# A change to a kernel

A Trainium2 kernel in raw Bass. Each change is traced through the code before it is run; then its result is given, and at the end why.

## The inputs

From the reference program:

~~~python
D_MODEL = 1024
BATCH = 1
SEQ = 256
DEPTH = 1
N_MOD = 6
EPS = 1e-6
GM_CHUNK = 128
GM_HEAD = 128
GM_GROUPS = D_MODEL // GM_HEAD
GM_WIDTH = GM_GROUPS * GM_HEAD
SSM_INNER = 2 * D_MODEL
SSM_HEAD_DIM = 64
SSM_HEADS = SSM_INNER // SSM_HEAD_DIM
SSM_GROUPS = 8
SSM_STATE = 128
SSM_CONV = 4
SSM_CHUNK = 128
CONV_DIM = SSM_INNER + 2 * SSM_GROUPS * SSM_STATE
D_FF = 4 * D_MODEL
IN_SIZES = (GM_WIDTH, GM_WIDTH, SSM_INNER, CONV_DIM, SSM_HEADS, D_MODEL, D_MODEL)
IN_WIDTH = sum(IN_SIZES)
MOBA_HEAD_DIM = 64
MOBA_HEADS = (D_MODEL // 2) // MOBA_HEAD_DIM
MOBA_WIDTH = MOBA_HEADS * MOBA_HEAD_DIM
MOBA_BLOCK = 256
MOBA_TOPK = 3
Q_BLOCK = 128
GLA_HEADS = 4
GLA_VAL_DIM = (D_MODEL // 2) // GLA_HEADS
GLA_KEY_DIM = GLA_VAL_DIM // 2
GLA_VWIDTH = GLA_HEADS * GLA_VAL_DIM
GLA_KWIDTH = GLA_HEADS * GLA_KEY_DIM
GLA_GATE_RANK = 16
GLA_GATE_TAU = 16.0
GLA_CHUNK = 64
MIX_WIDTH = MOBA_WIDTH + GLA_VWIDTH
D_FF_2 = 256 * ((8 * D_MODEL // 3 + 255) // 256)
CONV_WIDTH = 3
def setup_inputs(seed=0):
    out = dict(first_inputs(seed))
    for name, value in second_inputs(seed + 1).items():
        if name != "x":
            out[name + "_2"] = value
    return out
def setup_inputs(seed=0):
    import zlib
    import numpy as np
    out = dict(_drawn_inputs(seed))
    spreads = {}
    factors = {'gm_norm_w': 8.0,
     'gm_bs': 3.605,
     'conv_b': 8.0,
     'd_skip': 5.008,
     'ssm_norm_w': 4.883,
     'attn_norm_g_2': 3.033,
     'b_gate_2': 2.853,
     'gla_norm_g_2': 6.55,
     'ffn_norm_g_2': 3.97,
     'conv_b_2': 4.075,
     'final_norm_g_2': 2.848}
    for name, (base, spread) in spreads.items():
        noise = np.random.default_rng([zlib.crc32(name.encode()), seed]).standard_normal(out[name].shape)
        drawn = base * np.exp(spread * noise) if base else spread * noise
        out[name] = jnp.asarray(drawn.astype(out[name].dtype))
    for name, factor in factors.items():
        out[name] = (out[name] * factor).astype(out[name].dtype)
    return out
~~~

## The kernel

This version passes the check below. Parts that the changes do not touch are left out, as marked.

~~~python
from contextlib import ExitStack, contextmanager
import concourse.bass as bass
from concourse import mybir
ALU = mybir.AluOpType
ACT = mybir.ActivationFunctionType
AX_X = mybir.AxisListType.X
F32 = mybir.dt.float32
F32R = mybir.dt.float32r
U32 = mybir.dt.uint32
P = 128
T = 256
TT = T // P
D = 1024
KT = D // P
EPS = 1e-6
NT = 4
SLOTS = 4
GROUPS_SGU = 8
HEADS = 32
SSD_GROUPS = 8
# ... lines 21 to 23 left out
GLA_HEADS = 4
# ... lines 25 to 34 left out
STAGES = [("v", 2, 1), ("u", 2, 1), ("xbc", 8, 1), ("zg", 8, 1), ("gm", 2, 1), ("ssm", 2, 2), ("out", 2, 1),
          ("ff1", 8, 1), ("ff2", 2, 4), ("in2", 6, 1), ("out2", 2, 1), ("up", 11, 1), ("down", 2, 3)]
GROUP, _g = {}, 0
for _name, _c, _n in STAGES:
    GROUP[_name] = _g
    _g += _c * _n
# ... lines 41 to 47 stand in the diff
FIRST_ORDER = [0, 1, 4, 5, 8, 9, 2, 3, 6, 7, 10, 11]
PE_MOD = 2
N_HALF = 6
# ... lines 51 to 77 left out
def two_blocks(nc, panels, x_t, cols_d, square_d, ws_t, bs_rows, wdt_d, wglr_d, wgu_d, rope_d, levels_d, neg_d, out):
    with ExitStack() as ctx:
        def at(name, kb, shape, dt=F32):
            return nc.alloc_sbuf_tensor_at(name, [P] + shape, dt, offset=16896 + int(kb * 1024))
        def sem(name):
            return ctx.enter_context(nc.semaphore(name))
# ... lines 84 to 87 left out
        xres = at("xres", 48, [KT, T])
        act_hi = at("act_hi", 56, [KT, T], F32R)
        act_lo = at("act_lo", 64, [KT, T], F32R)
# ... lines 91 to 125 left out
        gqk = at("gqk", 84, [4, T])
# ... lines 127 to 130 left out
        scores_t = at("scores_t", 104, [3, GLA_HEADS, P])
        glog = at("glog", 110, [2, T])
        glr_sb = nc.alloc_sbuf_tensor_at("glr_sb", [16, T], F32, offset=16896 + 112 * 1024)
# ... lines 134 to 136 left out
        rope_c = at("rope_c", 127, [2, NT, T])
        rope_s = at("rope_s", 164, [NT, T])
        og_stat = at("og_stat", 200.5, [2, GLA_HEADS * TT])
# ... lines 140 to 148 stand in the diff
        square = at("square", 178.25, [4, P])
        ones = at("ones", 180.25, [P])
        avg_d = at("avg_d", 180.75, [P])
# ... lines 152 to 156 left out
        zero8 = at("zero8", 182.6875, [8])
# ... lines 158 to 166 left out
        wglr = at("wglr", 191.5, [KT, 16])
        wglr_hi = at("wglr_hi", 192.5, [KT, 16], F32R)
        wglr_lo = at("wglr_lo", 193.5, [KT, 16], F32R)
# ... lines 170 to 174 left out
        stat = at("stat", 204.875, [4, TT])
        small = at("small", 204.5, [96])
        exp_a = at("exp_a", 205, [HEADS])
        junk = at("junk", 205.25, [16])
        upto, after, ident, turn = (square[:, i, :] for i in range(4))
        proj_ps = ctx.enter_context(nc.psum_tensor("proj_ps", [P, 2, NT * T], F32))
        aux = ctx.enter_context(nc.psum_tensor("aux", [P, 4, 512], F32))
# ... lines 182 to 186 left out
        used = sem("used")
        evac_act = sem("evac_act")
        evac_dve = sem("evac_dve")
        names = {
            "SP or GpSimd or ACT loads": "cols_in wdt_in early_in sgu_in late_in",
# ... lines 192 to 198 stand in the diff
            "SSD": "stg_ok upto_ok xw_ok cin_ok t_mm cb_mm seg_mm cum_mm st_mm y_mm xdt_ok cbm_ok m_ok y_ok "
                   "btok_ok decay_ok ecum_ok state_ok",
            "gated group norm": "silu_z sig_ok g_ok g2_ok gsq_ok gs_mm gs_ok grt_ok gdiag_ok grow_mm yb_f yb_h yb0_ok yb_ok",
            "mixers' sum": "mix_f mix_h mix_ok",
            "first MLP": "sq_ok ffhi_ok ff_ok",
            "GLA": "glr_mm glr_ok gate_mm gx_abs gx_exp gx_u gx_ln gx_inv lev_d lev_e lev_x lev_mm lev_ok "
# ... lines 205 to 208 left out
            "a register's wait was carried (read by nobody)": "settled",
        }
        S = {n: sem(n) for line in names.values() for n in line.split()}
        def col(name, k=0, n=1):
            return cols[:, COL[name] + k:COL[name] + k + n]
# ... lines 214 to 217 left out
        def _(sp):
# ... lines 219 to 222 left out
            def load_mod(half, rs):
                for r in rs:
                    for a in range(2):
                        dst = mod_first[:, half * KT + 2 * r:half * KT + 2 * r + 2, 512 * a:512 * a + 512]
# ... lines 227 to 234 left out
            def load_mod_pair(rg, first, par, s):
                free(rg, s)
                k, n = 2 * par + s // 2, 512 * (s % 2)
                pair = panels[bass.ds(first * SLOTS + (N_MOD_FIRST + k), 2, step=2 * SLOTS), :, n:n + 512]
# ... lines 239 to 278 left out
        def _(pool):
            step = Steps(pool, S["pool_step"])
# ... lines 281 to 356 left out
        def _(act):
            def split_hi(g, s, rg=None):
                rg = landed_group(g) if rg is None else rg
                act.wait_ge(landed[s], rg * 16 + 16)
                need(act, used, g * SLOTS + (s + 1 - SLOTS))
                nc.scalar.copy(w_hi[:, s, :], raw[:, s, :]).then_inc(hi_done, 1)
            def split_all(g, rg=None):
                for s in range(SLOTS):
                    split_hi(g, s, rg)
            def evac(dst, g, par, func=ACT.Copy):
                act.wait_ge(used, g * SLOTS + SLOTS)
                if not isinstance(g, int):
                    settle(act)
                src = proj_ps[:, par].rearrange("p (n t) -> p n t", n=dst.shape[1])
                if func == ACT.Copy:
                    return nc.scalar.copy(dst, src).then_inc(evac_act, 1)
                return nc.scalar.activation(dst, src, func).then_inc(evac_act, 1)
            def squares(ks, res=None, weight=None):
                for k in ks:
                    if res is None:
                        act.wait_ge(x_in[k // 4], 16)
                    else:
                        act.wait_ge(S["res_ok"], res + k + 1)
# ... lines 380 to 385 stand in the diff
                if src is None:
                    act.wait_ge(S["ms_mm"], n + 1)
                nc.scalar.activation(stat[:, 0], aux[:, 2, 0:TT] if src is None else src, ACT.Sqrt, bias=eps[:]
                                     ).then_inc(S["rt_done"], 1)
            def norm_hi(a, shift, beside, ks=range(KT)):
                for k in ks:
                    act.wait_ge(S["nrm_t"], KT * a + k + 1)
                    nc.scalar.activation(act_hi[:, k], tmp_a[:, k], ACT.Identity, bias=shift(k)).then_inc(S["nrm_hi"], 1)
                    beside(k)
            def ahead(g):
                return lambda k: split_hi(g, SLOTS - 1) if k == 3 else None
            act.wait_ge(S["cols_in"], 16)
            act.wait_ge(S["ready"], N_READY)
            nc.scalar.activation(silu_c[:], col("c", 0, 8), ACT.Silu).then_inc(S["c_ready"], 1)
            nc.scalar.activation(exp_a[:], col("a_log", 0, HEADS), ACT.Exp).then_inc(S["exp_a_ok"], 1)
            act.wait_ge(S["wdt_in"], 16)
            nc.scalar.copy(wdt_hi[:], wdt[:]).then_inc(S["narrow_hi_ok"], 1)
            squares(range(KT))
            act.wait_ge(S["ms_mm"], 1)
            nc.scalar.activation(flat(diag[:]), aux[:, 2, 0:T], ACT.Sqrt, bias=eps[:]).then_inc(S["rt_done"], 1)
# ... lines 406 to 426 left out
            nc.scalar.activation(small[:, 2:4], small[:, 0:2], ACT.Sqrt, bias=eps[:], scale=1.0 / D).then_inc(S["v_rt"], 1)
            split_hi(3, 2)
            split_hi(3, 3)
            act.wait_ge(used, 2 * N_HALF)
            nc.scalar.activation(u_sb[:, 0:4], aux[:, 2:4].rearrange("p a (n t) -> p (a n) t", n=2), ACT.Gelu_apprx_tanh
                                 ).then_inc(evac_act, 1)
            xbc0 = GROUP["xbc"]
            act.wait_ge(S["dt_abs"], 1)
            nc.scalar.activation(dts[:, 5], dts[:, 4], ACT.Exp, scale=-1.0).then_inc(S["dt_exp"], 1)
# ... lines 436 to 438 left out
            split_hi(xbc0, 1)
            act.wait_ge(S["dt_ok"], 1)
            nc.scalar.copy(a_hi[:], dts[:, 1]).then_inc(S["a_hi_ok"], 1)
            act.wait_ge(S["wend_mm"], 1)
            nc.scalar.activation(dts[:, 2, 0], aux[:, 1, 0:HEADS], ACT.Exp).then_inc(S["wend_ok"], 1)
            split_hi(xbc0, 2)
            split_hi(xbc0, 3)
            evac(u_sb[:, 4:8], GROUP["u"] + 1, 1, ACT.Gelu_apprx_tanh)
# ... lines 447 to 455 stand in the diff
            for c in range(8):
                for s in range(SLOTS - 1):
                    split_hi(GROUP["xbc"] + c + 1, s)
                    if c >= 1 and s == 1:
                        conv_silu(c - 1)
                if c == 0:
                    act.wait_ge(S["sgu_y"], 2)
                    nc.scalar.copy(ya_hi[:], u_sb[:]).then_inc(S["sgu_hi"], 1)
                act.wait_ge(used, (GROUP["xbc"] + c) * SLOTS + SLOTS)
# ... lines 465 to 470 left out
            nc.scalar.copy(ones_r[:], ones[:]).then_inc(S["sums_ok"], 1)
# ... lines 472 to 534 left out
            for j in range(2):
# ... lines 536 to 538 left out
                nc.scalar.copy(act_hi[:, 4 * j:4 * j + 4], zg[:, 16 + 4 * j:20 + 4 * j]).then_inc(S["mix_h"], 1)
# ... lines 540 to 548 left out
            def ff1_step(c, par):
                split_all(c + (GROUP["ff1"] + 1), c + (landed_group(GROUP["ff1"]) + 1))
                evac(relu_sb[:, par].rearrange("p (n t) -> p n t", n=NT), c + GROUP["ff1"], par, ACT.Relu)
                act.wait_ge(S["sq_ok"], c + 1)
                settle(act)
                nc.scalar.copy(ff_hi[:, bass.ds(c * NT, NT), :], sq_sb[:, par].rearrange("p (n t) -> p n t", n=NT)
                               ).then_inc(S["ffhi_ok"], 1)
            with act.Fori(0, 4) as i:
                ff1_step(i * 2, 0)
                ff1_step(i * 2 + 1, 1)
# ... lines 559 to 591 stand in the diff
            split_hi(i2 + 2, 1)
            act.wait_ge(S["gx_u"], 1)
            nc.scalar.activation(glog[:], gt[:, 2], ACT.Ln).then_inc(S["gx_ln"], 1)
            act.wait_ge(S["gx_ln"], 1)
            nc.scalar.activation(og2[:, 0:2], glog[:], ACT.Exp, scale=-1.0).then_inc(S["gx_inv"], 1)
            split_hi(i2 + 2, 2)
            split_hi(i2 + 2, 3)
            evac(q_sb[:], i2 + 1, 1)
# ... lines 600 to 609 left out
            def moba_exp(w):
                act.wait_ge(S["max_ok"], w + 1)
                n = 4 if w < 2 else 2
                for h in range(n):
                    part = prob[:, w, h * (512 // n):(h + 1) * (512 // n)]
                    last = nc.scalar.activation(part, part, ACT.Exp, bias=small[:, 32 + 4 * w + h:33 + 4 * w + h], scale=0.125,
# ... lines 616 to 620 left out
            def moba_high(half):
                act.wait_ge(S["ym_mm"], half + 1)
                nc.scalar.copy(flat(mix_hi[:, 4 + 2 * half:6 + 2 * half]), aux[:, 2 + half]).then_inc(S["ym_h"], 1)
            for w in range(2 * SLOTS):
# ... lines 625 to 632 left out
                if w == 1:
                    act.wait_ge(S["og_ms"], 1)
                    nc.scalar.activation(og_stat[:, 0], proj_ps[:, 0, 0:GLA_HEADS * TT], ACT.Sqrt, bias=eps[:]).then_inc(S["og_rt"], 1)
# ... lines 636 to 639 left out
                if w == 2:
                    act.wait_ge(S["gla_f"], 1)
                    nc.scalar.copy(mix_hi[:, 0:4], og[:]).then_inc(S["gla_h"], 1)
# ... lines 643 to 674 stand in the diff
                if j == 1:
                    root_table()
                squares(range(4 * j, 4 * j + 4), RES_DOWN)
            root(4)
        @block.vector
        def _(dve):
            step = Steps(dve, S["dve_step"])
            tt, ts, stt = nc.vector.tensor_tensor, nc.vector.tensor_scalar, nc.vector.scalar_tensor_tensor
            def split_lo(g, s):
                dve.wait_ge(hi_done, g * SLOTS + (s + 1))
                tt(out=w_lo[:, s, :], in0=raw[:, s, :], in1=w_hi[:, s, :].bitcast(F32), op=ALU.subtract).then_inc(taken, 1)
            def split_all(g):
                for s in range(SLOTS):
                    split_lo(g, s)
            def mod_panel(src, k, done, count, first=0):
                c_k = silu_c[:, k:k + 1]
                if k == first:
                    ts(out=mod_acc[:], in0=src, scalar1=c_k, scalar2=0.0, op0=ALU.mult, op1=ALU.add).then_inc(done, 1)
# ... lines 693 to 714 left out
            def inverse(n, dst):
                dve.wait_ge(S["rt_done"], n + 1)
                step(nc.vector.reciprocal(dst, stat[:, 0]))
            def broadcast(n, src, wait=True):
                tt(out=diag[:], in0=spread(ident, 1, TT), in1=spread(src, 2, P), op=ALU.mult).then_inc(S["rs_done"], 1)
                if wait:
                    dve.wait_ge(S["rs_mm"], n)
            rs_ps = aux[:, 3, 0:T]
            def norm_apply(a, scale, shift, beside, ks=range(KT), rs=rs_ps):
                for pair in ks[::2]:
                    for k in (pair, pair + 1):
                        stt(out=tmp_a[:, k], in0=xres[:, k], scalar=scale(k), in1=rs, op0=ALU.mult,
                            op1=ALU.mult).then_inc(S["nrm_t"], 1)
                    for k in (pair, pair + 1):
                        dve.wait_ge(S["nrm_hi"], KT * a + k + 1)
                        dve.wait_ge(S["nrm_t"], KT * a + k + 1)
                        stt(out=act_lo[:, k], in0=tmp_a[:, k], scalar=shift(k), in1=act_hi[:, k].bitcast(F32),
                            op0=ALU.add, op1=ALU.subtract).then_inc(S["nrm_lo"], 1)
# ... lines 733 to 738 stand in the diff
                step(stt(out=small_part, in0=small_part, scalar=-1.0, in1=inverse_u, op0=ALU.mult, op1=ALU.mult))
                step(tt(out=ln, in0=ln, in1=small_part, op=ALU.add))
            def add_residual(par, nts, gate=None, j=None):
                for nt in nts:
                    k = 4 * (par if j is None else j) + nt
                    src = proj_ps[:, par, nt * T:nt * T + T]
                    if gate is None:
                        last = tt(out=xres[:, k], in0=xres[:, k], in1=src, op=ALU.add)
                    else:
                        last = stt(out=xres[:, k], in0=src, scalar=modc[:, gate + k:gate + k + 1], in1=xres[:, k],
                                   op0=ALU.mult, op1=ALU.add)
                    last.then_inc(S["res_ok"], 1)
# ... lines 751 to 756 left out
            nc.vector.memset(zero8[:], 0.0).then_inc(S["ready"], 1)
# ... lines 758 to 822 left out
            tt(out=a_lo[:], in0=dts[:, 1], in1=a_hi[:].bitcast(F32), op=ALU.subtract).then_inc(S["a_parts_ok"], 1)
# ... lines 824 to 826 left out
            dve.wait_ge(evac_act, EVAC_XBC)
            for g in range(GROUPS_SGU):
                if g % 2 == 0:
                    dve.wait_ge(S["sgu_mm"], g // 2 + 1)
                last = stt(out=sgu_t[:, g].rearrange("p (c i) -> p c i", c=TT),
                           in0=aux[:, g // 2, (g % 2) * T:(g % 2) * T + T].rearrange("p (c i) -> p c i", c=TT),
                           scalar=col("gm_norm_w", g), in1=spread(bs_sb[:, g], 1, TT), op0=ALU.mult, op1=ALU.add)
# ... lines 834 to 840 stand in the diff
                    for nt in tiles:
                        out = acc[:, c % 2, nt, back:T]
                        if n == 0 and pair == 0:
                            dve.wait_ge(first_tap, c + 1)
                        elif n == 0:
# ... lines 846 to 852 stand in the diff
                earlier_taps(c, pair, conv_acc, 4, lambda k, j: col("conv_w", 4 * k + j), S["tap_act"], EVAC_XBC,
                             S["tap_dve"], S["conv_done"])
            for c in range(9):
# ... lines 856 to 859 left out
                if c == 0:
                    dve.wait_ge(S["sgu_hi"], 1)
                    dve.wait_ge(S["sgu_y"], 2)
                    tt(out=ya_lo[:], in0=u_sb[:], in1=ya_hi[:].bitcast(F32), op=ALU.subtract).then_inc(S["sgu_done"], 1)
# ... lines 864 to 914 left out
            for q in range(4):
                dve.wait_ge(S["grow_mm"], q + 1)
                for k in range(4 * q, 4 * q + 4):
                    last = stt(out=xbc[:, k], in0=xbc[:, k], scalar=col("ssm_norm_w", k),
# ... lines 919 to 948 left out
            dve.wait_ge(used, (GROUP["out"] + 2) * SLOTS)
            add_residual(1, (2, 3), 16)
            split_lo(GROUP["ff1"], 2)
            dve.wait_ge(S["res_ok"], RES_OUT + KT)
# ... lines 953 to 955 left out
            def ff1_step(c, par):
                split_all(c + (GROUP["ff1"] + 1))
                dve.wait_ge(evac_act, c + (EVAC_FF1 + 1))
                tt(out=sq_sb[:, par], in0=relu_sb[:, par], in1=relu_sb[:, par], op=ALU.mult).then_inc(S["sq_ok"], 1)
                dve.wait_ge(S["ffhi_ok"], c + 1)
                tt(out=ff_lo[:, bass.ds(c * NT, NT), :], in0=sq_sb[:, par].rearrange("p (n t) -> p n t", n=NT),
                   in1=ff_hi[:, bass.ds(c * NT, NT), :].bitcast(F32), op=ALU.subtract).then_inc(S["ff_ok"], 1)
# ... lines 963 to 965 left out
            step(tt(out=small[:, 88:96], in0=col("final_norm_w", 0, KT), in1=col("attn_g", 0, KT), op=ALU.mult))
            for g in range(4):
# ... lines 968 to 997 stand in the diff
                step(last)
            dve.wait_ge(S["gate_mm"], 1)
            for t in range(2):
# ... lines 1001 to 1006 stand in the diff
            dve.wait_ge(S["gx_exp"], 1)
            ts(out=gt[:, 2], in0=gt[:, 1], scalar1=1.0, scalar2=None, op0=ALU.add).then_inc(S["gx_u"], 1)
            split_lo(i2 + 2, 1)
# ... lines 1010 to 1013 left out
            step(stt(out=gt[:, 0], in0=og[:, 0:2], scalar=0.0, in1=glog[:], op0=ALU.min, op1=ALU.subtract))
# ... lines 1015 to 1017 left out
            for t in range(2):
                last = nc.vector.tensor_tensor_scan(out=glog[:, t], data0=gt[:, 1, t], data1=gt[:, 0, t], initial=0.0,
# ... lines 1020 to 1028 left out
            def level_pick(l):
# ... lines 1030 to 1037 left out
                for t in range(TT):
                    last = nc.vector.copy_predicated(
# ... lines 1040 to 1089 left out
            for w in range(2 * SLOTS):
                if w == 2:
                    dve.wait_ge(S["og_row"], 1)
                    step(tt(out=og[:], in0=og[:], in1=proj_ps[:, 0].rearrange("p (n t) -> p n t", n=GLA_HEADS), op=ALU.mult))
                    for h in range(GLA_HEADS):
                        last = stt(out=og[:, h], in0=og[:, h], scalar=col("gla_g", h), in1=gr_sb[:, h], op0=ALU.mult, op1=ALU.mult)
                    last.then_inc(S["gla_f"], 1)
                if w == 3:
                    dve.wait_ge(S["gla_f"], 1)
                    dve.wait_ge(S["gla_h"], 1)
                    tt(out=mix_lo[:, 0:4], in0=og[:], in1=mix_hi[:, 0:4].bitcast(F32), op=ALU.subtract).then_inc(S["gla_ok"], 1)
                if w < UNITS:
                    moba_max(w)
                split_lo(i2 + 6 + w // SLOTS, w % SLOTS)
                if w == 1:
                    dve.wait_ge(S["og_rt"], 1)
                    step(nc.vector.reciprocal(og_stat[:, 1], og_stat[:, 0]))
                    tt(out=og2[:].rearrange("p h (t i) -> p (h t) i", t=TT), in0=spread(ident, 1, GLA_HEADS * TT),
                       in1=spread(og_stat[:, 1], 2, P), op=ALU.mult).then_inc(S["og_diag"], 1)
                if w < UNITS:
                    moba_normalise(w)
# ... lines 1111 to 1129 stand in the diff
            def glu_low(c):
                dve.wait_ge(S["glu_h"], c + 1)
                part = slice(2 * c, 2 * c + 2)
                tt(out=glu_lo[:, part, :], in0=glu_sb[:, c % 2], in1=glu_hi[:, part, :].bitcast(F32),
# ... lines 1134 to 1149 stand in the diff
            add_residual(1, range(NT), j=0)
            for g in range(3, 5):
                split_all(GROUP["down"] + g + 1)
            dve.wait_ge(S["bank_done"], 4)
            add_residual(0, (0, 1), j=1)
            dve.wait_ge(used, (GROUP["down"] + 6) * SLOTS)
            add_residual(0, (2, 3), j=1)
            dve.wait_ge(S["res_ok"], RES_DOWN + KT)
            inverse(5, stat[:, 1])
            broadcast(5, stat[:, 1])
            for k in range(KT):
                last = stt(out=tmp_a[:, k], in0=xres[:, k], scalar=col("final_g", k), in1=rs_ps, op0=ALU.mult, op1=ALU.mult)
                if k % 2:
                    last.then_inc(S["fin_ok"], 1)
        @block.tensor
        def _(pe):
            mm = nc.tensor.matmul
            def panel(g, s, par, x_hi, x_lo, k0=0, first=False, last=False, rg=None, ks=2, release=1, acc=None, nts=range(NT)):
                rg = landed_group(g) if rg is None else rg
                pe.wait_ge(taken, rg * SLOTS + (s + 1))
                for nt in nts:
                    dst = (proj_ps[:, par] if acc is None else acc)[:, nt * T:nt * T + T]
                    for k in range(ks):
                        hi = w_hi[:, s, k * 512 + nt * P:k * 512 + nt * P + P]
                        lo = w_lo[:, s, k * 512 + nt * P:k * 512 + nt * P + P]
                        xh, xl = x_hi[:, k0 + k], x_lo[:, k0 + k]
                        mm(dst, hi, xh, start=first and k == 0 and nt % 2 == 0, stop=False, skip_group_check=True)
                        mm(dst, hi, xl, start=False, stop=False, skip_group_check=True)
                        ins = mm(dst, lo, xh, start=False, stop=last and k == ks - 1, skip_group_check=True)
                if release:
                    ins.then_inc(used, release)
                return ins
# ... lines 1182 to 1189 left out
            def keep_clock(n):
                for _ in range(n):
                    mm(aux[:, 0], ones[:], flat(square[:]), start=True, stop=True)
            def chunk(g, par, rg=None, x_ready=None):
                for s in range(SLOTS):
                    if x_ready:
                        pe.wait_ge(x_ready[0], x_ready[1] + 2 * s + 2)
                    panel(g, s, par, act_hi, act_lo, 2 * s, s == 0, s == SLOTS - 1, rg)
            def token_panel(g, s, par, k0, first=False, last=False):
                pe.wait_ge(taken, landed_group(g) * SLOTS + (s + 1))
                for t in range(TT):
                    dst = proj_ps[:, par, t * 512:t * 512 + 512]
# ... lines 1202 to 1208 left out
            def mean_square(n, ks, weighted=False):
                for k in ks:
                    for w, (sq, done, summed) in enumerate(((tmp_b, "sq_done", "sq_sum"), (tmp_a, "sqw_done", "sqw_sum"))[:1 + weighted]):
                        if k == 0:
                            pe.wait_ge(S[summed], 1 if w else n)
                        else:
                            pe.wait_ge(S[done], (0 if w else KT * n) + k + 1)
                        for t in range(TT):
                            ins = mm(aux[:, 2, w * TT + t:w * TT + t + 1], sq[:, k, t * P:t * P + P], avg_d[:, 0:1],
                                     start=k + w + t == 0, stop=k == KT - 1, skip_group_check=True)
                if KT - 1 in ks:
                    ins.then_inc(S["ms_mm"], 1)
            def row_of(n):
                pe.wait_ge(S["rs_done"], n)
                mm(aux[:, 3, 0:T], ones[:], flat(diag[:]), start=True, stop=True).then_inc(S["rs_mm"], 1)
# ... lines 1224 to 1250 left out
            def dt_part(ks):
                for k in ks:
                    for t in range(TT):
                        dst = aux[:, 0, t * HEADS:t * HEADS + HEADS]
# ... lines 1255 to 1303 left out
            def group_sum(g):
                last = isinstance(g, int) and g == SSD_GROUPS - 1
# ... lines 1306 to 1315 left out
            def ssd(g, par, mod, first=False, last=False):
                x_hi, x_lo = (ya_hi, ya_lo) if last else (act_hi, act_lo)
# ... lines 1318 to 1406 left out
            pe.wait_ge(S["res_ok"], RES_OUT + KT)
            with pe.Fori(0, 4) as i:
                for par in range(2):
                    c = i * 2 + par
                    pe.wait_ge(evac_act, c + (EVAC_FF1 - 1))
                    chunk(c + GROUP["ff1"], par, c + landed_group(GROUP["ff1"]), (S["nrm_lo"], KT))
            for j in range(2):
                pe.wait_ge(evac_act, EVAC_FF1 + 7 + j)
                for g in range(4 - j):
                    for s in range(SLOTS):
                        pe.wait_ge(S["ff_ok"], (8 * g + 2 * s) // 4 + 1)
                        panel(GROUP["ff2"] + 4 * j + g, s, j, ff_hi, ff_lo, 8 * g + 2 * s, g == 0 and s == 0, g == 3 and s == 3)
                        if (j, g, s) == (1, 1, 0):
# ... lines 1420 to 1442 stand in the diff
            for t in range(2):
# ... lines 1444 to 1450 stand in the diff
                else:
                    pe.wait_ge(S["lev_x"], l)
                if l >= 2:
                    pe.wait_ge(S["lev_ok"], l - 1)
                bank = 2 * (l % 2)
                for t in range(1 if l == 8 else TT):
                    for h in range(GLA_HEADS):
                        rows, pair = slice(64 * (h % 2), 64 * (h % 2) + 64), h // 2
                        if l == 0:
                            keys, queries = (gqk[rows, a + pair, t * P:t * P + P] for a in (2, 0))
                        elif l == 8:
                            keys, queries = (gx[rows, (l - 1) % 2, pair * T + a * P:pair * T + a * P + P] for a in (0, 1))
                        else:
                            keys = queries = gx[rows, (l - 1) % 2, pair * T + t * P:pair * T + t * P + P]
                        at_col = (2 * t + pair) * P
# ... lines 1466 to 1472 stand in the diff
            pe.wait_ge(evac_act, EVAC_IN2 + 3)
            for s in range(SLOTS):
                token_panel(i2 + 4, s, 0, 2 * s, s == 0, s == SLOTS - 1)
# ... lines 1476 to 1521 left out
            for w in range(2 * SLOTS):
# ... lines 1523 to 1536 left out
                if w == 0:
                    pe.wait_ge(evac_act, EVAC_IN2 + 5)
                    pe.wait_ge(S["lev_ok"], 9)
                    for h in range(GLA_HEADS):
                        dst = proj_ps[:, 0, h * T:h * T + T]
# ... lines 1542 to 1555 left out
                for v in ((), (), (), (), (0, 1), (2, 3), (4,), (5,))[w]:
                    moba_values(v)
            for n in range(4, 6):
# ... lines 1559 to 1574 stand in the diff
                    c = i * 2 + (4 - par)
                    pe.wait_ge(S["fc_done"], c * NT - NT)
                    chunk(c + GROUP["up"], par, c + landed_group(GROUP["up"]))
            for j in range(2):
                par = (j + 1) % 2
                pe.wait_ge(S["fc_done"], (10 + j) * NT)
# ... lines 1581 to 1595 left out
def kernel(**inputs):
# ... lines 1597 to 1625 left out
    def taps(m):
# ... lines 1627 to 1632 left out
        "ffn_g": tiles(w["ffn_norm_g_2"][0]), "fconv_w": taps(glu_order(w["conv_w_2"][0])),
        "fconv_b": tiles(glu_order(w["conv_b_2"][0])), "final_g": tiles(w["final_norm_g_2"]),
# ... lines 1635 to 1667 left out
~~~

## The check

Each version is built for the chip and then run in the instruction-level simulator with its race detector on. The run must end, and the outputs must be finite and agree with the reference within bounds. A version can fail by a data race, a semaphore race, a deadlock, NaN or inf, wrong values, a read of memory that it has not written, or a refusal by the build. The simulator fills memory that was never written with NaN and refuses most reads of bytes that still belong to an earlier tile.

## Change 1, to the kernel above

~~~diff
--- before.py
+++ after.py
@@ -41,7 +41,7 @@
 MOD_PAIRS_FIRST = 2
 N_MOD_FIRST = MOD_PAIRS_FIRST * KT
 N_RAW = _g + 8
-EVAC_XBC, EVAC_ZG, EVAC_FF1, EVAC_IN2, EVAC_UP = 4, 12, 20, 28, 34
+EVAC_XBC, EVAC_ZG, EVAC_FF1, EVAC_IN2, EVAC_UP = 4, 12, 20, 27, 33
 RES_OUT, RES_FF2, RES_OUT2, RES_DOWN = 0, 8, 16, 24
 N_READY = 7
 UNITS = 6
@@ -140,9 +140,15 @@
         mix_hi = at("mix_hi", 136, [KT, T], F32R)
         mix_lo = at("mix_lo", 144, [KT, T], F32R)
         prob = at("prob", 152, [6, 512])
+        rr_sb = at("rr_sb", 152, [T])
+        pre2_hi = at("pre2_hi", 136, [KT, T], F32R)
+        pre2_lo = at("pre2_lo", 144, [KT, T], F32R)
         prob_t = at("prob_t", 164, [6, 512])
         glu_hi = at("glu_hi", 72, [GLU_TILES, T], F32R)
         glu_lo = at("glu_lo", 94, [GLU_TILES, T], F32R)
+        pre3_hi = at("pre3_hi", 94, [KT, T], F32R)
+        pre3_lo = at("pre3_lo", 102, [KT, T], F32R)
+        up0 = at("up0", 110, [NT, T])
         fconv_acc = at("fconv_acc", 125, [2, NT, T])
         glu_sb = at("glu_sb", 133, [2, 2, T])
         cols = at("cols", 176, [NCOLS])
@@ -192,7 +198,7 @@
             "an engine's own steps": "dve_step pool_step",
             "memsets and first conversions": "ready c_ready narrow_hi_ok narrow_ok ws_masked exp_a_ok",
             "modulation": "mod_acc_ok mod_mm mod_done",
-            "RMS norms": "sq_done ms_mm rt_done rs_done nrm_t nrm_hi nrm_lo sqw_done sq_sum sqw_sum rs_mm ratio_ok res_ok bank_done",
+            "RMS norms": "sq_done ms_mm rt_done rs_done nrm_t nrm_hi nrm_lo sqw_done sq_sum sqw_sum rs_mm ratio_ok res_ok bank_done pre_hi pre_lo rr_ok",
             "SGU": "v_ss v_rt v_ready sgu_mm sgu_y sgu_hi sgu_done",
             "dt": "dt_mm dt_abs dt_exp dt_u dt_ln dt_ok a_hi_ok a_parts_ok sums_ok wend_mm wend_ok",
             "convolution": "tap_act tap_dve conv_done xbc_done",
@@ -380,6 +386,13 @@
                     nc.scalar.activation(tmp_b[:, k], xres[:, k], ACT.Square).then_inc(S["sq_done"], 1)
                     if weight:
                         nc.scalar.activation(tmp_a[:, k], xres[:, k], ACT.Square, scale=weight(k)).then_inc(S["sqw_done"], 1)
+            def unscaled_hi(ks, dst, res, scale):
+                for k in ks:
+                    act.wait_ge(S["res_ok"], res + k + 1)
+                    nc.scalar.activation(dst[:, k], xres[:, k], ACT.Identity, bias=zero8[:, 0:1], scale=scale(k)).then_inc(S["pre_hi"], 1)
+            def row_scale(n):
+                act.wait_ge(S["rs_mm"], n)
+                nc.scalar.copy(rr_sb[:], aux[:, 3, 0:T]).then_inc(S["rr_ok"], 1)
             def root_table():
                 nc.scalar.activation(junk[:, 15:16], eps[:], ACT.Sqrt)
             def root(n, src=None):
@@ -447,9 +460,10 @@
             def conv_silu(c):
                 act.wait_ge(S["conv_done"], NT * (c + 1))
                 nc.scalar.activation(xbc[:, NT * c:NT * c + NT], conv_acc[:, c % 2], ACT.Silu).then_inc(S["xbc_done"], 1)
-            def last_tap(c, acc, w, b, done):
+            def last_tap(c, acc, w, b, done, src=None):
                 for nt in range(NT):
-                    ins = nc.scalar.activation(acc[:, c % 2, nt], proj_ps[:, c % 2, nt * T:nt * T + T], ACT.Identity,
+                    tile_nt = proj_ps[:, c % 2, nt * T:nt * T + T] if src is None else src[:, nt]
+                    ins = nc.scalar.activation(acc[:, c % 2, nt], tile_nt, ACT.Identity,
                                                bias=b(NT * c + nt), scale=w(NT * c + nt))
                     if nt % 2:
                         ins.then_inc(evac_act if nt == NT - 1 else done, 1)
@@ -559,33 +573,33 @@
             final_w = lambda k: col("final_norm_w", k)
             for g in range(4):
                 split_all(GROUP["ff2"] + g + 1)
+            scale2 = lambda k: small[:, 88 + k:89 + k]
+            act.wait_ge(S["late_in"], 80)
+            nc.scalar.copy(wglr_hi[:], wglr[:]).then_inc(S["narrow_hi_ok"], 1)
+            unscaled_hi(range(4), pre2_hi, RES_FF2, scale2)
             squares(range(4), RES_FF2, final_w)
             for g in range(4, 7):
                 split_all(GROUP["ff2"] + g + 1)
             root_table()
+            unscaled_hi((4, 5), pre2_hi, RES_FF2, scale2)
             squares((4, 5), RES_FF2, final_w)
+            i2 = GROUP["in2"]
             for s in range(SLOTS - 1):
-                split_hi(GROUP["in2"], s)
+                split_hi(i2, s)
             squares((6, 7), RES_FF2, final_w)
+            unscaled_hi((6, 7), pre2_hi, RES_FF2, scale2)
+            split_hi(i2, 3)
             root(2)
             act.wait_ge(S["ratio_ok"], 1)
             root(3, stat[:, 3])
-            norm_hi(2, lambda k: zero8[:, k:k + 1], ahead(GROUP["in2"]))
-            act.wait_ge(S["late_in"], 80)
-            nc.scalar.copy(wglr_hi[:], wglr[:]).then_inc(S["narrow_hi_ok"], 1)
-            i2 = GROUP["in2"]
+            row_scale(2)
+            norm_hi(2, lambda k: zero8[:, k:k + 1], lambda k: split_hi(i2 + 1, k // 2) if k % 2 else None)
             def level_exp(e):
                 m = (LEVELS + [P])[e]
                 view = gd[:, e % 2].rearrange("p (n m) -> p n m", m=2 * m)
                 act.wait_ge(S["lev_d"], e + 1)
                 nc.scalar.activation(view[:, :, m:2 * m], view[:, :, m:2 * m], ACT.Exp)
                 nc.scalar.activation(view[:, :, 0:m], view[:, :, 0:m], ACT.Exp, scale=-1.0).then_inc(S["lev_e"], 1)
-            split_all(i2 + 1)
-            act.wait_ge(used, i2 * SLOTS + SLOTS)
-            nc.scalar.activation(gqk[:, 0:2], proj_ps[:, 0, 0:2 * T].rearrange("p (n t) -> p n t", n=2), ACT.Copy, scale=0.125)
-            nc.scalar.copy(gqk[:, 2:4], proj_ps[:, 0, 2 * T:].rearrange("p (n t) -> p n t", n=2)).then_inc(evac_act, 1)
-            act.wait_ge(S["glr_mm"], 1)
-            nc.scalar.copy(glr_sb[:], aux[0:16, 0, 0:T]).then_inc(S["glr_ok"], 1)
             split_hi(i2 + 2, 0)
             act.wait_ge(S["gx_abs"], 1)
             nc.scalar.activation(gt[:, 1], gt[:, 0], ACT.Exp, scale=-1.0).then_inc(S["gx_exp"], 1)
@@ -643,32 +657,41 @@
                 if w == 6:
                     moba_high(0)
             moba_high(1)
+            up, scale3 = GROUP["up"], lambda k: col("ffn_g", k)
+            split_hi(up, 0)
+            unscaled_hi((0, 1), pre3_hi, RES_OUT2, scale3)
+            split_hi(up, 1)
+            unscaled_hi((2, 3), pre3_hi, RES_OUT2, scale3)
             squares(range(4), RES_OUT2)
-            for s in range(2):
-                split_hi(GROUP["up"], s)
             root_table()
             squares((4, 5), RES_OUT2)
-            split_hi(GROUP["up"], 2)
+            unscaled_hi((4, 5), pre3_hi, RES_OUT2, scale3)
             squares((6, 7), RES_OUT2)
+            split_hi(up, 2)
+            unscaled_hi((6, 7), pre3_hi, RES_OUT2, scale3)
+            split_hi(up, 3)
             root(3)
-            norm_hi(3, lambda k: zero8[:, k:k + 1], ahead(GROUP["up"]))
+            row_scale(4)
+            norm_hi(3, lambda k: zero8[:, k:k + 1], lambda k: split_hi(up + 1, k // 2) if k % 2 else None)
             def gate_silu(c):
                 act.wait_ge(S["fc_done"], NT * (c + 1))
                 nc.scalar.activation(fconv_acc[:, c % 2, 0:2], fconv_acc[:, c % 2, 0:2], ACT.Silu).then_inc(S["fc_silu"], 1)
             def glu_high(c):
                 act.wait_ge(S["glu_f"], c + 1)
                 nc.scalar.copy(glu_hi[:, 2 * c:2 * c + 2], glu_sb[:, c % 2]).then_inc(S["glu_h"], 1)
-            for c in range(12):
+            fconv_w, fconv_b = (lambda k: col("fconv_w", 3 * k + 2)), (lambda k: col("fconv_b", k))
+            act.wait_ge(evac_dve, 6)
+            last_tap(0, fconv_acc, fconv_w, fconv_b, S["ftap_act"], up0)
+            for c in range(1, 12):
                 for s in range(SLOTS - 1):
-                    split_hi(GROUP["up"] + c + 1, s)
-                    if c >= 1 and s == 1:
+                    split_hi(up + c + 1, s)
+                    if s == 1:
                         gate_silu(c - 1)
-                if c >= 1:
-                    glu_high(c - 1)
+                glu_high(c - 1)
                 if c < 11:
-                    act.wait_ge(used, (GROUP["up"] + c) * SLOTS + SLOTS)
-                    last_tap(c, fconv_acc, lambda k: col("fconv_w", 3 * k + 2), lambda k: col("fconv_b", k), S["ftap_act"])
-                split_hi(GROUP["up"] + c + 1, SLOTS - 1)
+                    act.wait_ge(used, (up + c) * SLOTS + SLOTS)
+                    last_tap(c, fconv_acc, fconv_w, fconv_b, S["ftap_act"])
+                split_hi(up + c + 1, SLOTS - 1)
             for j in range(2):
                 for g in range(1 - j, 3 - j):
                     split_all(GROUP["down"] + 3 * j + g + 1)
@@ -733,6 +756,11 @@
                         beside(k)
             def ahead(g):
                 return lambda k: split_lo(g, SLOTS - 1) if k == KT - 1 else None
+            def unscaled_lo(ks, hi, lo, scale, count):
+                for n, k in enumerate(ks):
+                    dve.wait_ge(S["pre_hi"], count + k + 1)
+                    stt(out=lo[:, k], in0=xres[:, k], scalar=scale(k), in1=hi[:, k].bitcast(F32), op0=ALU.mult,
+                        op1=ALU.subtract).then_inc(S["pre_lo"], 1)
             def softplus_lost(e, u, small_part):
                 step(stt(out=small_part, in0=u, scalar=1.0, in1=e, op0=ALU.subtract, op1=ALU.subtract))
             def softplus_add(inverse_u, ln, small_part):
@@ -834,7 +862,7 @@
             last.then_inc(S["sgu_y"], 1)
             dve.wait_ge(S["sgu_y"], 1)
             tt(out=u_sb[:], in0=u_sb[:], in1=sgu_t[:], op=ALU.mult).then_inc(S["sgu_y"], 1)
-            def earlier_taps(c, pair, acc, taps, w, first_tap, last_evac, tap_sem, done):
+            def earlier_taps(c, pair, acc, taps, w, first_tap, last_evac, tap_sem, done, src=None):
                 tiles = (2 * pair, 2 * pair + 1)
                 behind = (c * NT + 2 * pair) * (taps - 2)
                 for n, back in enumerate(range(1, taps)):
@@ -846,7 +874,8 @@
                             dve.wait_ge(evac_act, last_evac + c + 1)
                         else:
                             dve.wait_ge(tap_sem, behind + 2 * (n - 1) + nt % 2 + 1)
-                        ins = stt(out=out, in0=proj_ps[:, c % 2, nt * T:nt * T + T - back], scalar=w(NT * c + nt, taps - 1 - back),
+                        behind_nt = proj_ps[:, c % 2, nt * T:nt * T + T - back] if src is None else src[:, nt, 0:T - back]
+                        ins = stt(out=out, in0=behind_nt, scalar=w(NT * c + nt, taps - 1 - back),
                                   in1=out, op0=ALU.mult, op1=ALU.add)
                         ins.then_inc(done if back == taps - 1 else tap_sem, 1)
             def conv_taps(c, pair):
@@ -968,30 +997,41 @@
                 split_all(GROUP["ff2"] + g + 1)
             dve.wait_ge(used, (GROUP["ff2"] + 4) * SLOTS)
             add_residual(0, range(NT), 40)
+            def lo2(ks):
+                unscaled_lo(ks, pre2_hi, pre2_lo, lambda k: small[:, 88 + k:89 + k], 0)
+            lo2(range(4))
+            dve.wait_ge(S["narrow_hi_ok"], 2)
+            tt(out=wglr_lo[:], in0=wglr[:], in1=wglr_hi[:].bitcast(F32), op=ALU.subtract).then_inc(S["narrow_ok"], 1)
             for g in range(4, 7):
                 split_all(GROUP["ff2"] + g + 1)
+            i2 = GROUP["in2"]
             dve.wait_ge(S["bank_done"], 2)
             add_residual(1, (0, 1), 40)
-            split_lo(GROUP["in2"], 0)
-            split_lo(GROUP["in2"], 1)
+            split_lo(i2, 0)
+            lo2((4, 5))
+            split_lo(i2, 1)
             dve.wait_ge(used, (GROUP["ff2"] + 8) * SLOTS)
             add_residual(1, (2, 3), 40)
-            split_lo(GROUP["in2"], 2)
+            split_lo(i2, 2)
+            lo2((6, 7))
+            split_lo(i2, 3)
             dve.wait_ge(S["res_ok"], RES_FF2 + KT)
             inverse(2, stat[:, 2])
             step(tt(out=stat[:, 3], in0=stat[:, 2], in1=aux[:, 2, TT:2 * TT], op=ALU.mult))
             tt(out=stat[:, 3], in0=stat[:, 3], in1=stat[:, 2], op=ALU.mult).then_inc(S["ratio_ok"], 1)
             inverse(3, stat[:, 1])
             step(tt(out=stat[:, 1], in0=stat[:, 1], in1=stat[:, 2], op=ALU.mult))
-            broadcast(2, stat[:, 1])
-            norm_apply(2, lambda k: small[:, 88 + k:89 + k], lambda k: zero8[:, k:k + 1], ahead(GROUP["in2"]))
-            dve.wait_ge(S["narrow_hi_ok"], 2)
-            tt(out=wglr_lo[:], in0=wglr[:], in1=wglr_hi[:].bitcast(F32), op=ALU.subtract).then_inc(S["narrow_ok"], 1)
-            step(nc.vector.memset(scores_t[:], 0.0))
-            i2 = GROUP["in2"]
-            split_all(i2 + 1)
-            dve.wait_ge(S["nrm_t"], 3 * KT)
-            broadcast(3, stat[:, 2], wait=False)
+            broadcast(2, stat[:, 1], wait=False)
+            dve.wait_ge(S["rr_ok"], 1)
+            def glr_scaled():
+                dve.wait_ge(S["glr_mm"], 1)
+                tt(out=glr_sb[:], in0=aux[0:16, 0, 0:T], in1=rr_sb[0:16, :], op=ALU.mult).then_inc(S["glr_ok"], 1)
+            def beside_norm2(k):
+                if k == 5:
+                    glr_scaled()
+                elif k % 2:
+                    split_lo(i2 + 1, {1: 0, 3: 1, 7: 2}[k])
+            norm_apply(2, lambda k: small[:, 88 + k:89 + k], lambda k: zero8[:, k:k + 1], beside_norm2, rs=rr_sb[:])
             def first_output(ks):
                 for k in ks:
                     last = stt(out=xres[:, k], in0=xres[:, k], scalar=col("final_norm_w", k), in1=rs_ps, op0=ALU.mult, op1=ALU.mult)
@@ -1001,6 +1041,15 @@
                 last = ts(out=og[:, t], in0=aux[:, 1, t * T:t * T + T], scalar1=col("b_gate", t), scalar2=None, op0=ALU.add)
             step(last)
             stt(out=gt[:, 0], in0=og[:, 0:2], scalar=-1.0, in1=og[:, 0:2], op0=ALU.mult, op1=ALU.max).then_inc(S["gx_abs"], 1)
+            dve.wait_ge(used, (i2 + 1) * SLOTS)
+            for nt in range(NT):
+                last = stt(out=gqk[:, nt], in0=proj_ps[:, 0, nt * T:nt * T + T], scalar=0.125 if nt < 2 else 1.0, in1=rr_sb[:],
+                           op0=ALU.mult, op1=ALU.mult)
+            last.then_inc(evac_dve, 1)
+            split_lo(i2 + 1, 3)
+            dve.wait_ge(S["nrm_t"], 3 * KT)
+            broadcast(3, stat[:, 2], wait=False)
+            step(nc.vector.memset(scores_t[:], 0.0))
             split_lo(i2 + 2, 0)
             dve.wait_ge(S["rs_mm"], 3)
             first_output(range(4))
@@ -1111,19 +1160,33 @@
                 if w == 6:
                     moba_low(0)
             moba_low(1)
+            up = GROUP["up"]
+            def lo3(ks):
+                unscaled_lo(ks, pre3_hi, pre3_lo, lambda k: col("ffn_g", k), KT)
             dve.wait_ge(used, GROUP["out2"] * SLOTS + 6)
             add_residual(0, range(NT))
-            split_lo(GROUP["up"], 0)
-            split_lo(GROUP["up"], 1)
+            split_lo(up, 0)
+            lo3((0, 1))
+            split_lo(up, 1)
             dve.wait_ge(S["bank_done"], 3)
             add_residual(1, (0, 1))
+            lo3((2, 3))
             dve.wait_ge(used, GROUP["out2"] * SLOTS + 8)
             add_residual(1, (2, 3))
-            split_lo(GROUP["up"], 2)
+            lo3((4, 5))
+            split_lo(up, 2)
+            lo3((6, 7))
+            split_lo(up, 3)
             dve.wait_ge(S["res_ok"], RES_OUT2 + KT)
             inverse(4, stat[:, 1])
-            broadcast(4, stat[:, 1])
-            norm_apply(3, lambda k: col("ffn_g", k), lambda k: zero8[:, k:k + 1], ahead(GROUP["up"]))
+            broadcast(4, stat[:, 1], wait=False)
+            dve.wait_ge(S["rr_ok"], 2)
+            norm_apply(3, lambda k: col("ffn_g", k), lambda k: zero8[:, k:k + 1],
+                       lambda k: split_lo(up + 1, k // 2) if k % 2 else None, rs=rr_sb[:])
+            dve.wait_ge(used, (up + 1) * SLOTS)
+            for nt in range(NT):
+                last = tt(out=up0[:, nt], in0=proj_ps[:, 0, nt * T:nt * T + T], in1=rr_sb[:], op=ALU.mult)
+            last.then_inc(evac_dve, 1)
             def glu_product(c):
                 dve.wait_ge(S["fc_silu"], c + 1)
                 tt(out=glu_sb[:, c % 2], in0=fconv_acc[:, c % 2, 0:2], in1=fconv_acc[:, c % 2, 2:4], op=ALU.mult).then_inc(S["glu_f"], 1)
@@ -1134,16 +1197,17 @@
                    op=ALU.subtract).then_inc(S["glu_ok"], 1)
             def fconv_taps(c, pair):
                 earlier_taps(c, pair, fconv_acc, 3, lambda k, j: col("fconv_w", 3 * k + j), S["ftap_act"], EVAC_UP,
-                             S["ftap_dve"], S["fc_done"])
-            for c in range(12):
+                             S["ftap_dve"], S["fc_done"], None if c else up0)
+            dve.wait_ge(evac_dve, 6)
+            for c in range(1, 12):
                 for s in range(SLOTS):
-                    if c and s < 2:
+                    if s < 2:
                         fconv_taps(c - 1, s)
-                    elif c and s == 2:
+                    elif s == 2:
                         glu_product(c - 1)
-                    elif c:
+                    else:
                         glu_low(c - 1)
-                    split_lo(GROUP["up"] + c + 1, s)
+                    split_lo(up + c + 1, s)
             for g in range(1, 3):
                 split_all(GROUP["down"] + g + 1)
             dve.wait_ge(used, (GROUP["down"] + 3) * SLOTS)
@@ -1420,23 +1484,26 @@
                             mean_square(2, (0,), True)
             by_banks(GROUP["ff2"] + 7, range(SLOTS), 1, ff_hi, ff_lo, lambda s: 24 + 2 * s,
                      between=lambda: mean_square(2, (4, 5), True))
-            keep_clock(1)
-            mean_square(2, (6, 7), True)
-            keep_clock(1)
-            row_of(2)
-            keep_clock(2)
+            def first_chunk(g, x_hi, x_lo, count, means, row):
+                for s in range(SLOTS):
+                    pe.wait_ge(S["pre_lo"], count + 2 * s + 2)
+                    panel(g, s, 0, x_hi, x_lo, 2 * s, s == 0, s == SLOTS - 1)
+                    if s == 0:
+                        means()
+                    if s == 1:
+                        row()
             i2 = GROUP["in2"]
-            pe.wait_ge(S["res_ok"], RES_FF2 + KT)
-            ready2 = (S["nrm_lo"], 2 * KT)
-            chunk(i2, 0, x_ready=ready2)
+            pe.wait_ge(S["res_ok"], RES_FF2 + KT // 2)
+            first_chunk(i2, pre2_hi, pre2_lo, 0, lambda: mean_square(2, (6, 7), True), lambda: row_of(2))
             pe.wait_ge(S["narrow_ok"], 2)
             for k in range(KT):
                 dst = aux[0:16, 0, 0:T]
-                mm(dst, wglr_hi[:, k], act_hi[:, k], start=k == 0, stop=False)
-                mm(dst, wglr_hi[:, k], act_lo[:, k], start=False, stop=False)
-                ins = mm(dst, wglr_lo[:, k], act_hi[:, k], start=False, stop=k == KT - 1)
+                mm(dst, wglr_hi[:, k], pre2_hi[:, k], start=k == 0, stop=False)
+                mm(dst, wglr_hi[:, k], pre2_lo[:, k], start=False, stop=False)
+                ins = mm(dst, wglr_lo[:, k], pre2_hi[:, k], start=False, stop=k == KT - 1)
             ins.then_inc(S["glr_mm"], 1)
-            row_of(3)
+            pe.wait_ge(S["res_ok"], RES_FF2 + KT)
+            pe.wait_ge(S["nrm_lo"], 2 * KT + 2)
             panel(i2 + 1, 0, 1, act_hi, act_lo, 0, True)
             pe.wait_ge(S["glr_ok"], 1)
             pe.wait_ge(S["late_in"], 80)
@@ -1444,7 +1511,10 @@
                 ins = mm(aux[:, 1, t * T:t * T + T], wgu[:, t * P:t * P + P], glr_sb[:], start=True, stop=True)
             ins.then_inc(S["gate_mm"], 1)
             for s in range(1, SLOTS):
+                pe.wait_ge(S["nrm_lo"], 2 * KT + 2 * s + 2)
                 panel(i2 + 1, s, 1, act_hi, act_lo, 2 * s, False, s == 3)
+                if s == 1:
+                    row_of(3)
             def level_mm(l):
                 if l == 0:
                     pe.wait_ge(S["gx_abs"], 1)
@@ -1466,7 +1536,10 @@
                         ins = mm(aux[:, bank + h % 2, at_col:at_col + P], keys, queries, start=True, stop=True)
                 ins.then_inc(S["lev_mm"], 1)
             for c in range(2):
-                pe.wait_ge(evac_act, EVAC_IN2 + 1 + c)
+                if c == 0:
+                    pe.wait_ge(evac_dve, 5)
+                else:
+                    pe.wait_ge(evac_act, EVAC_IN2 + 2)
                 for s in range(SLOTS):
                     panel(i2 + 2 + c, s, c, act_hi, act_lo, 2 * s, s == 0, s == 3)
                     level_mm(4 * c + s)
@@ -1559,16 +1632,12 @@
                 pe.wait_ge(S["ym_ok"], n % 2 + 1)
                 out2_panel(n)
             by_banks(o2 + 1, (2, 3), 1, mix_hi, mix_lo, lambda s: 2 * s, between=lambda: None)
-            mean_square(3, (0, 4, 5))
-            keep_clock(1)
-            mean_square(3, (6, 7))
-            keep_clock(1)
-            row_of(4)
-            keep_clock(2)
+            pe.wait_ge(S["res_ok"], RES_OUT2 + KT // 2)
+            first_chunk(GROUP["up"], pre3_hi, pre3_lo, KT, lambda: mean_square(3, (0, 4, 5, 6, 7)), lambda: row_of(4))
             pe.wait_ge(S["res_ok"], RES_OUT2 + KT)
-            for c in range(3):
+            for c in range(1, 3):
                 if c == 2:
-                    pe.wait_ge(S["fc_done"], NT)
+                    pe.wait_ge(evac_dve, 6)
                 chunk(GROUP["up"] + c, c % 2, x_ready=(S["nrm_lo"], 3 * KT))
             with pe.Fori(0, 4) as i:
                 for par in (1, 0):
~~~

### Trace

1. The hunks in order.
- Constants: `EVAC_IN2` 28→27, `EVAC_UP` 34→33.
- New SBUF names (KiB): `rr_sb` 152-153, `pre2_hi` 136-144, `pre2_lo` 144-152, `pre3_hi` 94-102, `pre3_lo` 102-110, `up0` 110-114. New semaphores `pre_hi pre_lo rr_ok`.
- ACT: `unscaled_hi`, `row_scale`, a `src` for `last_tap`. The `late_in` 80 wait and the `wglr_hi` copy move before the ff2 squares. The ACT evacuations of gqk and glr go. Norm 3 and the up loop are reordered.
- DVE: `unscaled_lo`, `src` for `earlier_taps`, `lo2`, `glr_scaled`, the gqk evacuation into `evac_dve`, a later `scores_t` memset, `lo3`, the `up0` evacuation.
- PE: `first_chunk` on unnormalised input, glr on `pre2`, new waits on `nrm_lo` and `evac_dve`, `keep_clock` calls gone.

2. Do the evacuation counts still fit? Eight ff1 evacuations take `evac_act` from 20 to 28. The gqk evacuation no longer counts, so q (i2+1) brings 29, which is `EVAC_IN2 + 2`, as PE's c=1 wait asks. i2+2 gives 30, matching `EVAC_IN2 + 3`; i2+4 gives 32, matching `EVAC_IN2 + 5`. After in2 the count is 33 = `EVAC_UP`, and `last_tap(0)` makes 34, for which `earlier_taps` waits. These close. The values 5 and 6 of `evac_dve` need four earlier increments, which are left out. A left-out reader of gqk that waits for `EVAC_IN2 + 1` would now be let through at 28; its lines are not printed.

3. Are the new operands legal? `stt(out=gqk..., in0=proj_ps, in1=rr_sb)` has one PSUM tensor and one SBUF tensor. The Trainium skill's PSUM page allows VectorE at most one tensor input from PSUM. `row_scale` reads PSUM on ACT. The `scale=scale(k)` operands are [P,1] views. `small[:, 88:96]` is written by a DVE `step` before the residual adds whose `res_ok` ACT awaits. Legal and ordered.

4. Does the algebra hold? hi+lo stands for xres·scale, and the row factor is applied after the matmul: gqk by `rr_sb` and 0.125, glr by `rr_sb[0:16]`, up chunk 0 by `rr_sb`. For norm 2, `stat[:, 1]` is already multiplied by `stat[:, 2]` before `broadcast(2)`. The values agree.

5. `pre_hi` and `pre_lo`: k runs 0-3, 4-5, 6-7 on both engines, so the counts run 1..8, then 9..16. `first_chunk` asks for 2,4,6,8 and then 10,12,14,16. Each count names the tiles that its panel reads.

6. PSUM reuse: in2 chunk 0 writes proj banks of par 0. `res_ok >= RES_FF2 + 4` means that DVE has added all four par 0 tiles. Means use `aux[:, 2]`, the row `aux[:, 3]`, glr `aux[0:16, 0]`. `row_of(3)` overwrites `aux[:, 3]` after `rs_done` 3, which DVE gives after `rr_ok`; ACT's read is then finished. For up, c=2 reuses par 0 after `evac_dve` 6. The Fori's first trip is c=3 and waits `fc_done` 8, which is chunk 1's. Clean.

7. Is there a cycle inside `first_chunk`? PE at s=1 waits in `row_of(2)` for `rs_done` 2. That needs `rt_done`, then `ms_mm` 3, from the means issued at s=0. DVE splits i2's slot 3 before that, and ACT's `split_hi(i2, 3)` needs only ff2 panels. At k=5 DVE waits `glr_mm`; PE reaches it after i2's panel 3, whose `taken` and `pre_lo` are given. ACT's `split_hi(i2 + 1, s)` waits for i2's panels only. The slots of i2+1 go 0,1,2 beside the norm, and 3 after gqk; PE waits in that order. For up, `row_of(4)`, `inverse(4)` and `root(3)` form the same chain. No cycle in these.

8. The lifetime of the aliases: `glu_lo` tiles 0-1 overwrite `pre3_hi` only after the taps from `up0`, so after chunk 0's panels. `up0` lies under `glu_lo` tiles 16-19, written at c=8 and 9, long after the taps of c=0. `mix_hi` overwrites `pre2` after GLA. Close. Whether `tmp_a` lies on `rr_sb` at 152 is in left-out lines.

9. The moved wait. ACT now runs `act.wait_ge(S["late_in"], 80)` before `unscaled_hi(range(4), ...)`, before `squares(range(4), RES_FF2, final_w)` and before `for g in range(4, 7): split_all(GROUP["ff2"] + g + 1)`. Formerly it ran after `norm_hi(2)`, when ff2 was complete. What must `late_in` wait for? 80 is five DMAs of 16. The late inputs of the signature are `wglr_d, wgu_d, rope_d, levels_d, neg_d`, five. The load names are only `cols_in wdt_in early_in sgu_in late_in`, so rope most naturally counts here. The issuing lines are left out, so this is an inference.

10. Where does rope land? Taking `rope_c` as the place: 127-135 KiB ([2,4,256] fp32 = 8 KiB). `ff_hi` and `ff_lo` each hold 32 tiles (index `24 + 2 * s` plus one reaches 31), 32 KiB each. What space do they have? 0-48 is taken by three 16 KiB weight buffers, inferred because xres starts at 48; xres and act fill 48-72; cols starts at 176. That leaves 72-176, 104 KiB.

11. Could ff avoid both rope and the new `pre2`/`rr_sb` at 136-153? Then free are 72-127 (55 KiB), 135-136 and 153-176 (23 KiB). Only one 32 KiB buffer fits. So either ff overlaps `rope_c`, or it overlaps `pre2`/`rr_sb`, of which `pre2` is written while ff2's second half still reads ff (`by_banks(GROUP["ff2"] + 7, ...)` reads both). With the natural packing, ff in 72-136, a rope load into `rope_c` must wait until ff2 has finished reading.

12. Consequence with rope under `late_in`: ACT waits for 80 and issues no split beyond `ff2 + 4`. DVE, after `add_residual(0, ...)`, stops in `lo2` at `pre_hi` 1, which ACT gives only after the wait. PE waits for `taken` of ff2 group 5, which needs `hi_done`. `used` never reaches the end of ff2, the rope load is never issued, and `late_in` stays below 80. The cycle closes: ACT → rope DMA → PE's ff2 reads → DVE → ACT. The old place of the wait had no such cycle.

13. Would a rope load counted apart break the argument? Yes. If the five counted are small tables at fixed places such as `wglr` at 191.5, the wait is met early. Then ACT merely runs on. No printed line decides this. Five named inputs and a count of 80 favour the first reading, as does the lack of another load semaphore.

14. Weighing. Counts, operands, PSUM order and new handshakes hold in the printed lines. The riskiest place is the hoisted `late_in` wait: by the space bound, one late load very probably cannot land before ff2 ends, while ff2 cannot end before ACT passes the wait. That would stop every schedule. The other doubts, a hidden gqk reader and the place of `tmp_a`, come later. The forecast is a hang, with real doubt from the unseen load lines.

Verdict before the run: it deadlocks (chance of passing: 37 in 100).

### Result

The version passed the check. It also gave the right result on a Trainium2 chip.

## Why change 1 passed

A near version failed with a data race:

~~~text
PsumBankConflict: PSUM bank conflict (core 0): Activation READ(aux) and the earlier DVE READ(aux) both use PSUM bank 7, partitions 0-31, and nothing orders them: the earlier instruction is DVE instruction #539 and engine Activation is only synchronized with DVE instructions through #537.
[cut]
~~~

From that version to this one:

~~~diff
--- before.py
+++ after.py
@@ -1022,8 +1022,8 @@
             inverse(3, stat[:, 1])
             step(tt(out=stat[:, 1], in0=stat[:, 1], in1=stat[:, 2], op=ALU.mult))
-            broadcast(2, stat[:, 1])
+            broadcast(2, stat[:, 1], wait=False)
+            dve.wait_ge(S["rr_ok"], 1)
             def glr_scaled():
                 dve.wait_ge(S["glr_mm"], 1)
-                dve.wait_ge(S["rr_ok"], 1)
                 tt(out=glr_sb[:], in0=aux[0:16, 0, 0:T], in1=rr_sb[0:16, :], op=ALU.mult).then_inc(S["glr_ok"], 1)
             def beside_norm2(k):
@@ -1032,5 +1032,5 @@
                 elif k % 2:
                     split_lo(i2 + 1, {1: 0, 3: 1, 7: 2}[k])
-            norm_apply(2, lambda k: small[:, 88 + k:89 + k], lambda k: zero8[:, k:k + 1], beside_norm2)
+            norm_apply(2, lambda k: small[:, 88 + k:89 + k], lambda k: zero8[:, k:k + 1], beside_norm2, rs=rr_sb[:])
             def first_output(ks):
                 for k in ks:
@@ -1180,8 +1180,8 @@
             dve.wait_ge(S["res_ok"], RES_OUT2 + KT)
             inverse(4, stat[:, 1])
-            broadcast(4, stat[:, 1])
+            broadcast(4, stat[:, 1], wait=False)
+            dve.wait_ge(S["rr_ok"], 2)
             norm_apply(3, lambda k: col("ffn_g", k), lambda k: zero8[:, k:k + 1],
-                       lambda k: split_lo(up + 1, k // 2) if k % 2 else None)
-            dve.wait_ge(S["rr_ok"], 2)
+                       lambda k: split_lo(up + 1, k // 2) if k % 2 else None, rs=rr_sb[:])
             dve.wait_ge(used, (up + 1) * SLOTS)
             for nt in range(NT):
~~~

The easiest place to break is the row of scales in `aux[:, 3]`. `row_of` writes it on TensorE, and the new `row_scale` reads it on ACT after `rs_mm`. In the near version DVE also read it: `broadcast` waited for the same `rs_mm`, then `norm_apply` used its default `rs=rs_ps`, which is `aux[:, 3, 0:T]`. Both readers were released by one event, and nothing ordered ACT's read against DVE's first two multiplies; the later ones follow ACT's `nrm_hi`.

The message reports exactly two reads of `aux` in bank 7, ACT against an earlier DVE instruction. It names no source lines, but the only reads of bank 7 that the repair changes are DVE's in `norm_apply`, so the pair is `row_scale` and such a multiply; that it is norm 2, the first to run, and not norm 3 is likely.

The deciding rule is in the message and in the Trainium skill's PSUM page: two engines on one bank and quadrant collide, reads against reads included.

This version has `broadcast(2, stat[:, 1], wait=False)`, `dve.wait_ge(S["rr_ok"], 1)` and `rs=rr_sb[:]`, so DVE reads ACT's SBUF copy after it completes. Norm 3 has the same form with `rr_ok` 2. `first_output` still reads `rs_ps`, but only after `rr_ok` 1 and `rs_mm` 3. Before the change there was no `row_scale`, so these norms had DVE as the row's reader.

The trace in hindsight. Step 10 went wrong, and steps 12 and 14 with it. Step 10 took `rope_c` as the place where the rope load lands, but that load goes to `rope_sb`, outside ff's space; step 12 built a cycle on the first, and step 14 forecast a hang from it. The sizes and the space bound in steps 10 and 11 recount correctly, but they say only where `rope_c` lies, not where rope lands or which semaphore counts it. Step 13 conceded that no printed line decides it, yet it and step 9 leaned on a lack of other load semaphores. That is false: `act.wait_ge(x_in[k // 4], 16)` and `act.wait_ge(landed[s], rg * 16 + 16)` show loads counted outside that names line. The pass shows that 80 is reached in time; which loads make it up stays unprinted.

Step 6 followed the overwrite of `aux[:, 3]` by `row_of(3)` but never asked whether ACT and DVE read that bank together. The printed `rs=rr_sb[:]` and the `rr_ok` waits close that question. Step 3 checked operand legality, and order only for `small[:, 88:96]`. The counts in steps 2, 5, 6 and 8 recount correctly.

To carry over. When a change adds a second engine's read of a PSUM row, check that the two readers are ordered with each other, not only after the writer; handing on an SBUF copy behind its own semaphore does this.
